# A change to a kernel

A Trainium2 kernel in Tile for eight cores. Each change is traced through the code before it is run; then its result is given, and at the end why.

## The inputs

From the reference program:

~~~python
D_MODEL = 1024
BATCH = 1
SEQ = 2048
DEPTH = 1
D_MIX = D_MODEL
D_POOL = D_MIX // 2
POOL_WINDOWS = (2, 4, 8, 16)
N_POOL_GROUPS = len(POOL_WINDOWS)
POOL_GROUP = D_POOL // N_POOL_GROUPS
D_CONV = D_MIX - D_POOL
CONV_WIDTH = 3
D_PROJ = D_POOL + 3 * D_CONV
N_EXPERTS = 16
N_EXPERT_GROUPS = 4
EXPERTS_PER_GROUP = N_EXPERTS // N_EXPERT_GROUPS
TOP_K = 2
D_EXPERT = D_MODEL // 2
EXPERT_BLOCK = 128
ALPHA = float((2 * DEPTH) ** 0.25)
BETA = float((8 * DEPTH) ** -0.25)
LN_EPS = 1e-5
kernel_name = "hybrid_pool_conv_grouped_moe_deepnorm"
_drawn_inputs = setup_float32
def setup_float32(seed: int = 0) -> dict:
    key = jax.random.key(0)
    ks = jax.random.split(key, 20)
    f32 = jnp.float32
    nrm = lambda k, shape: jax.random.normal(k, shape, f32)
    return {
        "x": nrm(ks[0], (BATCH, SEQ, D_MODEL)),
        "ln_in_g": 1.0 + 0.02 * nrm(ks[1], (D_MODEL,)),
        "ln_in_b": 0.02 * nrm(ks[2], (D_MODEL,)),
        "w_in": nrm(ks[3], (DEPTH, D_MODEL, D_PROJ)) * D_MODEL ** -0.5,
        "pool_w": nrm(ks[4], (DEPTH, N_POOL_GROUPS, POOL_GROUP, POOL_GROUP)) * POOL_GROUP ** -0.5,
        "pool_scale": 1.0 + 0.1 * nrm(ks[5], (DEPTH, D_POOL)),
        "conv_w": nrm(ks[6], (DEPTH, CONV_WIDTH, D_CONV)) * CONV_WIDTH ** -0.5,
        "conv_b": 0.02 * nrm(ks[7], (DEPTH, D_CONV)),
        "w_out": nrm(ks[8], (DEPTH, D_MIX, D_MODEL)) * (D_MIX ** -0.5 * BETA),
        "ln1_g": 1.0 + 0.02 * nrm(ks[9], (DEPTH, D_MODEL)),
        "ln1_b": 0.02 * nrm(ks[10], (DEPTH, D_MODEL)),
        "w_router": nrm(ks[11], (D_MODEL, N_EXPERTS)) * D_MODEL ** -0.5,
        "router_bias": 0.01 * nrm(ks[12], (N_EXPERTS,)),
        "exp_w1": nrm(ks[13], (DEPTH, N_EXPERTS, D_MODEL, D_EXPERT)) * D_MODEL ** -0.5,
        "exp_w3": nrm(ks[14], (DEPTH, N_EXPERTS, D_MODEL, D_EXPERT)) * D_MODEL ** -0.5,
        "exp_w2": nrm(ks[15], (DEPTH, N_EXPERTS, D_EXPERT, D_MODEL)) * (D_EXPERT ** -0.5 * BETA),
        "ln2_g": 1.0 + 0.02 * nrm(ks[16], (DEPTH, D_MODEL)),
        "ln2_b": 0.02 * nrm(ks[17], (DEPTH, D_MODEL)),
    }
def setup_float32(seed=0):
    import zlib
    import numpy as np
    out = dict(_drawn_inputs(seed))
    spreads = {}
    factors = {}
    for name, (base, spread) in spreads.items():
        noise = np.random.default_rng([zlib.crc32(name.encode()), seed]).standard_normal(out[name].shape)
        drawn = base * np.exp(spread * noise) if base else spread * noise
        out[name] = __import__('jax').numpy.asarray(drawn.astype(out[name].dtype))
    for name, factor in factors.items():
        out[name] = (out[name] * factor).astype(out[name].dtype)
    return out
def setup_inputs():
    return {k: jnp.asarray(v).astype(jnp.bfloat16) for k, v in setup_float32(0).items()}
~~~

## The kernel

This version passes the check below.

~~~python
import contextlib
import numpy as np
import concourse.bass as bass
from concourse import mybir
from concourse.replica_groups import get_cc_xor_peer_info
BF = mybir.dt.bfloat16
F32 = mybir.dt.float32
I32 = mybir.dt.int32
ALU = mybir.AluOpType
ACT = mybir.ActivationFunctionType
AX = mybir.AxisListType
G8 = [list(range(8))]
P = 128
D = 1024
T = 256
H = 16
TH = T + H
C = 48
NB = C // 16
SW = 8 * C + 2
NE = 16
DOWN = (4, 5, 0, 1, 2, 3)
ALPHA = float(2 ** 0.25)
EPS = 1e-5
WINS = (2, 4, 8, 16)
RSQRT_MAGIC = 1597463007.0
def input_shard_spec():
    return {}
def core_table():
    tab = np.zeros((8, P, 65), np.float32)
    for c in range(8):
        tab[c, :, 64] = 0.0 if c == 0 else 1.0
        for g, w in enumerate(WINS):
            for i in range(16):
                n = min(i + 1, w) if c == 0 else w
                tab[c, :, g * 16 + i] = 1.0 / n
    return tab
def const_tables():
    ident = np.eye(P, dtype=np.float32)
    su = np.triu(np.ones((P, P), np.float32), 1)
    ones = np.ones((P, P), np.float32)
    iota1 = np.tile(np.arange(1, C + 1, dtype=np.float32), (P, 1))
    tri = np.zeros((4, 4), np.float32)
    for e in range(4):
        for o in range(4):
            tri[e, o] = 1.0 if o < e else 0.0
    tri = np.tile(tri.reshape(1, 16), (P, 1))
    gk = np.tile(np.array([4, 3, 2, 1], np.float32), (P, 1))
    return np.concatenate([ident, su, ones, iota1, tri, gk], axis=1).astype(np.float32)
def kernel(tc, ins, outs):
    nc = tc.nc
    V = nc.vector
    out = outs[0]
    NCON = 3 * P + C + 20
    ctab = nc.inline_tensor(core_table(), name="core_tab")
    ktab = nc.inline_tensor(const_tables(), name="const_tab")
    with contextlib.ExitStack() as st:
        pw = st.enter_context(tc.sbuf_pool(name="wts", bufs=1))
        pc = st.enter_context(tc.sbuf_pool(name="consts", bufs=1))
        pa = st.enter_context(tc.sbuf_pool(name="acts", bufs=1))
        sb3 = st.enter_context(tc.sbuf_pool(name="stage", bufs=3))
        wk = st.enter_context(tc.sbuf_pool(name="work", bufs=2))
        pp = st.enter_context(tc.psum_pool(name="ps", bufs=2))
        x = ins["x"]
        xb = pa.tile([P, 6, D], BF, name="xb", tag="xb")
        xt = xb[:, 0:2]
        xn = xb[:, 2:4]
        xh = xb[:H, 4]
        xnh = xb[:H, 5]
        vec0 = pc.tile([16, P], BF, name="vec0")
        nc.sync.dma_start(out=vec0[0:8, :], in_=ins["ln_in_g"][:].rearrange("(k p) -> k p", p=P))
        nc.sync.dma_start(out=vec0[8:16, :], in_=ins["ln_in_b"][:].rearrange("(k p) -> k p", p=P))
        pid = nc.sync.partition_id()
        con = pc.tile([P, NCON], BF, name="con")
        nc.gpsimd.dma_start(out=con[:], in_=ktab[:, :])
        vecs = pc.tile([36, P], BF, name="vecs")
        row = 0
        for nm, n in (("ln1_g", 8), ("ln1_b", 8), ("pool_scale", 4), ("conv_w", 12), ("conv_b", 4)):
            a = ins[nm]
            if nm == "conv_w":
                src = a[0].rearrange("w (k p) -> (w k) p", p=P)
            else:
                src = a[0].rearrange("(k p) -> k p", p=P)
            nc.gpsimd.dma_start(out=vecs[row:row + n, :], in_=src)
            row += n
        ident = con[:, 0:P]
        su = con[:, P:2 * P]
        ones = con[:, 2 * P:3 * P]
        iota1 = con[:, 3 * P:3 * P + C]
        tri = con[:, 3 * P + C:3 * P + C + 16]
        gk = con[:, 3 * P + C + 16:3 * P + C + 20]
        idf = pc.tile([P, P], F32, name="idf")
        nc.sync.dma_start(out=xh, in_=x[0, bass.ds(((pid + 7) % 8) * T + (T - H), H), :])
        nc.sync.dma_start(out=xt[:, 0, :], in_=x[0, bass.ds(pid * T, P), :])
        nc.sync.dma_start(out=xt[:, 1, :], in_=x[0, bass.ds(pid * T + P, P), :])
        tab = pc.tile([P, 65], F32, name="tab")
        nc.sync.dma_start(out=tab[:], in_=ctab[bass.ds(pid, 1), :, :].rearrange("o p f -> p (o f)"))
        win = pw.tile([P, 8, 2048], BF, name="win", tag="big")
        wsrc = ins["w_in"][0].rearrange("(k p) f -> p k f", p=P)
        poolw = pc.tile([P, 4, P], BF, name="poolw")
        for lo in (0, 1536, 1024, 512):
            nc.sync.dma_start(out=win[:, :, lo:lo + 512], in_=wsrc[:, :, lo:lo + 512])
            if lo == 0:
                nc.sync.dma_start(out=poolw[:], in_=ins["pool_w"][0].rearrange("g c d -> c g d"))
        bc = {}
        def load_bc(nm):
            t_ = pc.tile([P, D], BF, name="bc_" + nm, tag="bc", bufs=3)
            a = ins[nm]
            a = a[:] if nm.startswith("ln_in") else a[0]
            nc.sync.dma_start(out=t_[:], in_=a.partition_broadcast(P))
            bc[nm] = t_
        load_bc("ln_in_g")
        load_bc("ln_in_b")
        wout = pw.tile([P, 8, D], BF, name="wout", tag="wout")
        for lo in (0, 512):
            nc.sync.dma_start(out=wout[:, :, lo:lo + 512], in_=ins["w_out"][0].rearrange("(k p) f -> p k f", p=P)[:, :, lo:lo + 512])
        wr = pc.tile([P, 8, NE], BF, name="wr")
        nc.sync.dma_start(out=wr[:], in_=ins["w_router"].rearrange("(k p) e -> p k e", p=P))
        rb = pc.tile([P, NE], BF, name="rb")
        nc.sync.dma_start(out=rb[:], in_=ins["router_bias"][:].partition_broadcast(P))
        w1 = [pw.tile([P, 8, 512], BF, name=f"w1_{j}") for j in range(2)]
        w3 = [pw.tile([P, 8, 512], BF, name=f"w3_{j}") for j in range(2)]
        w2 = [pw.tile([P, 4, D], BF, name=f"w2_{j}") for j in range(2)]
        load_bc("ln1_g")
        for j in range(2):
            if j == 1:
                load_bc("ln1_b")
            e = pid * 2 + j
            nc.sync.dma_start(out=w1[j][:], in_=ins["exp_w1"][0, bass.ds(e, 1)].rearrange("o (k p) f -> p (o k) f", p=P))
            nc.sync.dma_start(out=w3[j][:], in_=ins["exp_w3"][0, bass.ds(e, 1)].rearrange("o (k p) f -> p (o k) f", p=P))
            nc.sync.dma_start(out=w2[j][:], in_=ins["exp_w2"][0, bass.ds(e, 1)].rearrange("o (k p) f -> p (o k) f", p=P))
        load_bc("ln2_g")
        load_bc("ln2_b")
        one1 = pc.tile([1, P], F32, name="one1")
        V.memset(one1[:], 1.0)
        warm = pc.tile([1, 2], F32, name="warm")
        nc.scalar.activation(warm[:, 0:1], one1[:, 0:1], ACT.Exp)
        V.tensor_copy(idf[:], ident)
        R = [pp.tile([P, 512], F32, name=f"R{i}", tag=f"R{i}", bufs=1) for i in range(4)]
        Q = [pp.tile([P, 512], F32, name=f"Q{i}", tag=f"Q{i}", bufs=1) for i in range(2)]
        cnt = {"R": 0, "Q": 0}
        def nextR(ring=4, base=0):
            key = "R%d%d" % (ring, base)
            cnt[key] = cnt.get(key, 0) + 1
            return R[base + (cnt[key] - 1) % ring]
        def nextQ():
            cnt["Q"] += 1
            return Q[(cnt["Q"] - 1) % 2]
        def rsqrt_steps(rs, var, eps=EPS):
            v = wk.tile([P, 1], F32, name="rv")
            y = wk.tile([P, 1], F32, name="ry")
            a = wk.tile([P, 1], F32, name="ra")
            return (
                lambda: V.tensor_scalar(v[:], var, 256.0, 256.0 * eps, ALU.mult, ALU.add),
                lambda: V.tensor_scalar(y[:].bitcast(I32), v[:].bitcast(I32), -0.5, RSQRT_MAGIC, ALU.mult, ALU.add),
                lambda: V.scalar_tensor_tensor(a[:], y[:], v[:], y[:], ALU.mult, ALU.mult),
                lambda: V.scalar_tensor_tensor(y[:], a[:], -3.0, y[:], ALU.add, ALU.mult),
                lambda: V.scalar_tensor_tensor(a[:], y[:], v[:], y[:], ALU.mult, ALU.mult),
                lambda: V.scalar_tensor_tensor(rs, a[:], -12.0, y[:], ALU.add, ALU.mult),
            )
        v0T = pc.tile([P, 16], F32, name="v0T")
        vT = pc.tile([P, 36], F32, name="vT")
        hT = pa.tile([P, 8, TH], BF, name="hT")
        hres = [sb3.tile([P, D], F32, name=f"hres{t}", tag="st") for t in range(2)]
        mvi = pc.tile([P, 3, 2], F32, name="mvi")
        rsi = pc.tile([P, 3], F32, name="rsi")
        nmi = pc.tile([P, 3], F32, name="nmi")
        V.memset(mvi[:], 1.0)
        tv0 = pp.tile([P, 16], BF, name="tv0", tag="sm", bufs=2)
        nc.tensor.transpose(tv0[:], vec0[:, :], con[:16, 0:16])
        V.tensor_copy(v0T[:], tv0[:])
        for i in range(18):
            for lo in ((0, 256) if i < 4 else (0,)):
                nc.tensor.matmul(R[i % 4 if i < 4 else 3][:, lo:lo + 256], ident, con[:, 0:256], start=True, stop=True)
        halo_src = ((xt[:, 0, :], xn[:, 0, :], P, H), (xh, xnh, H, 0), (xt[:, 1, :], xn[:, 1, :], P, H + P))
        s6i = [wk.tile([P, 2, 6], F32, name="s6i") for _ in range(2)]
        tpi = {}
        def bn_in(i, q):
            V.bn_stats(s6i[i // 2][:, q, :], xt[:, i // 2, q * 512:(q + 1) * 512])
            if q == 1:
                V.bn_aggr(mvi[:, i, :], s6i[i // 2][:])
        def scale_steps(i):
            tail = lambda: V.scalar_tensor_tensor(nmi[:, i:i + 1], mvi[:, i, 0:1], -1.0, rsi[:, i:i + 1], ALU.mult, ALU.mult)
            return rsqrt_steps(rsi[:, i:i + 1], mvi[:, i, 1:2]) + ((tail,) if i != 1 else ())
        def norm_in(i):
            src, dst, p, lo = halo_src[i]
            hi_ = D if i == 1 else 512
            V.tensor_scalar(dst[:, 0:hi_], src[:, 0:hi_], mvi[:p, i, 0:1], rsi[:p, i:i + 1], ALU.subtract, ALU.mult)
            if i == 1:
                tp = Q[0][:].bitcast(BF)[:, 0:8 * H].rearrange("p (k n) -> p k n", n=H)
                tpi[i] = [tp]
                for k in range(8):
                    nc.tensor.transpose(tp[:, k, :], dst[:, k * P:(k + 1) * P], con[:p, 0:p])
                return
            nc.scalar.activation(dst[:, hi_:D], src[:, hi_:D], ACT.Identity, scale=rsi[:p, i:i + 1], bias=nmi[:p, i:i + 1])
            tpi[i] = [pp.tile([P, 4, P], BF, name="tp", tag="sm", bufs=2) for _ in range(2)]
            for k in range(8):
                nc.tensor.transpose(tpi[i][k // 4][:, k % 4, :], dst[:, k * P:(k + 1) * P], ident)
        def affine_in(i):
            src, dst, p, lo = halo_src[i]
            if i == 1:
                tp = tpi[i][0]
                th_ = wk.tile([P, 8, H], F32, name="th_", bufs=1)
                V.tensor_tensor(th_[:], tp[:, :, 0:H], v0T[:, 0:8].unsqueeze(2).to_broadcast([P, 8, H]), ALU.mult)
                V.tensor_tensor(th_[:], th_[:], v0T[:, 8:16].unsqueeze(2).to_broadcast([P, 8, H]), ALU.add)
                V.tensor_scalar(hT[:, :, 0:H], th_[:], tab[:, 64:65], None, ALU.mult)
                return
            for k in range(8):
                o_ = hT[:, k, lo:lo + p]
                tp = tpi[i][k // 4][:, k % 4, :]
                if k < 4:
                    V.tensor_scalar(o_, tp, v0T[:, k:k + 1], v0T[:, 8 + k:9 + k], ALU.mult, ALU.add)
                else:
                    nc.scalar.activation(o_, tp, ACT.Identity, scale=v0T[:, k:k + 1], bias=v0T[:, 8 + k:9 + k])
        def residual_in(t):
            i = 2 * t
            nc.gpsimd.tensor_scalar(hres[t][:], xt[:, t, :], mvi[:, i, 0:1], rsi[:, i:i + 1], ALU.subtract, ALU.mult)
            nc.gpsimd.tensor_tensor(hres[t][:], hres[t][:], bc["ln_in_g"][:], ALU.mult)
            nc.gpsimd.tensor_tensor(hres[t][:], hres[t][:], bc["ln_in_b"][:], ALU.add)
        nmh = pc.tile([H, 1], F32, name="nmh")
        nc.scalar.activation(xnh, xh, ACT.Identity, scale=-1.0 / (32 * D), accum_out=nmh[:, 0:1])
        nc.scalar.activation(xnh, xh, ACT.Square, scale=1.0 / 32, bias=nmh[:, 0:1], accum_out=mvi[:H, 1, 1:2])
        nc.scalar.activation(mvi[:H, 1, 0:1], nmh[:, 0:1], ACT.Identity, scale=-32.0)
        with tc.manual_schedule(engines={mybir.EngineType.DVE}):
            bn_in(0, 0)
            bn_in(0, 1)
            for pair in zip(scale_steps(0), scale_steps(1) + (lambda: None,)):
                for step in pair:
                    step()
            norm_in(0)
            norm_in(1)
            affine_in(0)
            affine_in(1)
            bn_in(2, 0)
            bn_in(2, 1)
            for step in scale_steps(2):
                step()
            norm_in(2)
            affine_in(2)
        tv = pp.tile([P, 36], BF, name="tv", tag="sm", bufs=2)
        nc.tensor.transpose(tv[:], vecs[:, :], con[:36, 0:36])
        V.tensor_copy(vT[:], tv[:])
        vS = [pa.tile([P, TH], F32, name=f"vS{g}") for g in range(4)]
        zS = [pa.tile([P, TH], F32, name=f"zS{g}") for g in range(4)]
        catT = [pa.tile([P, 8, P], BF, name=f"catT{t}") for t in range(2)]
        def span(t):
            return (0, H + P) if t == 0 else (H + P, TH)
        def proj(ct, lo, hi):
            ps = nextR(2, 0 if lo < P else 2)
            for k in range(8):
                nc.tensor.matmul(ps[:, 0:hi - lo], win[:, k, ct * P:(ct + 1) * P], hT[:, k, lo:hi], start=(k == 0), stop=(k == 7))
            return ps
        pls = {}
        def pool_group(t, g):
            lo, hi = span(t)
            ps = proj(g, lo, hi)
            nc.scalar.copy(vS[g][:, lo:hi], ps[:, 0:hi - lo])
            b0 = t * P
            v = vS[g][:, b0:b0 + H + P]
            cur = v
            W = H + P
            for l in range(g + 1):
                sh = 1 << l
                lo_ = 2 * sh - 1
                nx = wk.tile([P, W], F32, name=f"s{l % 2}")
                V.tensor_tensor(nx[:, lo_:W], cur[:, lo_:W], cur[:, lo_ - sh:W - sh], ALU.add)
                cur = nx
            pl = wk.tile([P, P], BF, name="pl", bufs=7)
            V.scalar_tensor_tensor(pl[:], cur[:, H:W], 1.0 / WINS[g], v[:, H:W], ALU.mult, ALU.subtract)
            if t == 0:
                tm = wk.tile([P, H], F32, name="tm")
                V.tensor_tensor(tm[:], cur[:, H:2 * H], tab[:, g * 16:(g + 1) * 16], ALU.mult)
                V.tensor_tensor(pl[:, 0:H], tm[:], v[:, H:2 * H], ALU.subtract)
            pls[t, g] = pl
        def pool_mix(t, g):
            mx = nextR(2, 2 * t)
            nc.tensor.matmul(mx[:, 0:P], poolw[:, g, :], pls[t, g][:], start=True, stop=True)
            nc.scalar.activation(catT[t][:, g, :], mx[:, 0:P], ACT.Identity, scale=vT[:, 16 + g:17 + g])
        def conv_u(t, j):
            lo, hi = span(t)
            pu = proj(12 + j, lo, hi)
            nc.scalar.copy(zS[j][:, lo:hi], pu[:, 0:hi - lo])
        def conv_z(t, j):
            lo, hi = span(t)
            pz = proj(8 + j, lo, hi)
            V.tensor_tensor(zS[j][:, lo:hi], zS[j][:, lo:hi], pz[:, 0:hi - lo], ALU.mult)
        def conv_out(t, j):
            c0 = H + t * P
            z = zS[j]
            y = wk.tile([P, P], F32, name="y")
            nc.scalar.activation(y[:], z[:, c0:c0 + P], ACT.Identity, scale=vT[:, 28 + j:29 + j], bias=vT[:, 32 + j:33 + j])
            V.scalar_tensor_tensor(y[:], z[:, c0 - 1:c0 + P - 1], vT[:, 24 + j:25 + j], y[:], ALU.mult, ALU.add)
            V.scalar_tensor_tensor(y[:], z[:, c0 - 2:c0 + P - 2], vT[:, 20 + j:21 + j], y[:], ALU.mult, ALU.add)
            pb = proj(4 + j, c0, c0 + P)
            V.tensor_tensor(catT[t][:, 4 + j, :], y[:], pb[:, 0:P], ALU.mult)
        def each(f, t):
            for j in range(4):
                f(t, j)
        g32 = pc.tile([P, 8, NE], F32, name="g32")
        nc.gpsimd.tensor_tensor(g32[:], wr[:], vT[:, 0:8].unsqueeze(2).to_broadcast([P, 8, NE]), ALU.mult)
        b1b = pc.tile([P, 8], BF, name="b1b")
        nc.gpsimd.tensor_copy(b1b[:], vT[:, 8:16])
        bwr = pc.tile([1, NE], F32, name="bwr")
        def router_bias():
            pbw = pp.tile([P, NE], F32, name="pbw", tag="sm", bufs=2)
            for k in range(8):
                nc.tensor.matmul(pbw[0:1, :], b1b[:, k:k + 1], wr[:, k, :], start=(k == 0), stop=(k == 7))
            V.tensor_copy(bwr[:], pbw[0:1, :])
        x1 = [pa.tile([P, D], BF, name=f"x1_{t}") for t in range(2)]
        h1 = x1
        gate = [pa.tile([P, NE], F32, name=f"gate{t}") for t in range(2)]
        PA = [[pa.tile([P, 8, C], BF, name=f"PA{t}{j}") for j in range(2)] for t in range(2)]
        CT = [[pa.tile([P, NB, P], BF, name=f"CT{t}{j}") for j in range(2)] for t in range(2)]
        RX = [[None, None], [None, None]]
        rr = [None, None]
        def ln_scale(s6):
            mv = wk.tile([P, 2], F32, name="mv")
            V.bn_aggr(mv[:], s6[:])
            rs = wk.tile([P, 1], F32, name="rs")
            for step in rsqrt_steps(rs[:], mv[:, 1:2]):
                step()
            nm = wk.tile([P, 1], F32, name="nm")
            V.scalar_tensor_tensor(nm[:], mv[:, 0:1], -1.0, rs[:], ALU.mult, ALU.mult)
            return mv, rs, nm
        def out_proj_step(t, hf, pm, k):
            nc.tensor.matmul(pm[:], catT[t][:, k, :], wout[:, k, hf * 512:(hf + 1) * 512], start=(k == 0), stop=(k == 7))
        def out_proj(t, hfs=range(2)):
            pms = []
            for hf in hfs:
                pm = nextQ()
                for k in range(8):
                    out_proj_step(t, hf, pm, k)
                pms.append(pm)
            return pms
        def keep_warm(k):
            nc.tensor.matmul(R[0][:, 0:256], ident, con[:, 0:256], start=True, stop=True)
        s6s = {}
        def ln_1_half(t, hf, pm):
            r = rr[t] = hres[t]
            if hf == 0:
                s6s[t] = wk.tile([P, 2, 6], F32, name="s6l")
            sl = slice(hf * 512, (hf + 1) * 512)
            V.scalar_tensor_tensor(r[:, sl], r[:, sl], ALPHA, pm[:], ALU.mult, ALU.add)
            V.bn_stats(s6s[t][:, hf, :], r[:, sl])
        def ln_1(t):
            r = rr[t]
            mv, rs, nm = ln_scale(s6s[t])
            last = V.tensor_scalar(r[:, 0:512], r[:, 0:512], mv[:, 0:1], rs[:, :], ALU.subtract, ALU.mult)
            nc.scalar.activation(r[:, 512:D], r[:, 512:D], ACT.Identity, scale=rs[:, :], bias=nm[:, :])
            return last
        def ln_1_h1(t):
            nc.gpsimd.tensor_tensor(h1[t][:], rr[t][:], bc["ln1_g"][:], ALU.mult)
            nc.gpsimd.tensor_tensor(h1[t][:], h1[t][:], bc["ln1_b"][:], ALU.add)
        RS = [None, None]
        RK = [None, None]
        nt = pa.tile([1, 6], I32, name="nt")
        nf = pa.tile([1, 6], F32, name="nf")
        over = pc.tile([1, 1], I32, name="over")
        SX = {}
        x1Ts = {}
        def route_turn(t, q):
            if q == 0:
                x1Ts[t] = wk.tile([P, 8, P], F32, name="x1T", tag="xo", bufs=1)
            tx = pp.tile([P, 4, P], F32, name="tx", tag="sm", bufs=2)
            for k in range(4):
                nc.tensor.transpose(tx[:, k, :], rr[t][:, (4 * q + k) * P:(4 * q + k + 1) * P], idf[:])
            (V.tensor_copy if q == 0 else nc.scalar.copy)(x1Ts[t][:, 4 * q:4 * q + 4], tx[:])
        def route_logits(t, between):
            plg = pp.tile([P, NE], F32, name="plg", tag="sm", bufs=2)
            nc.tensor.matmul(plg[:], one1[:, :], bwr[:, :], start=True, stop=False)
            for k in range(8):
                between(k)
                nc.tensor.matmul(plg[:], x1Ts[t][:, k, :], g32[:, k, :], start=False, stop=(k == 7))
            return plg
        def route_choose(t, plg):
            rt = lambda shape, nm, dt=F32: wk.tile(shape, dt, name=nm, bufs=1)
            mx = rt([P, 1], "mx")
            V.tensor_reduce(mx[:], plg[:], AX.X, ALU.max, negate=True)
            ex = rt([P, NE], "ex")
            sm = rt([P, 1], "smx")
            nc.scalar.activation(ex[:], plg[:], ACT.Exp, bias=mx[:], accum_out=sm[:])
            V.reciprocal(sm[:], sm[:])
            pr = wk.tile([P, NE], F32, name="pr", bufs=2)
            V.tensor_scalar(pr[:], ex[:], sm[:], None, ALU.mult)
            sel = rt([P, NE], "sel")
            V.tensor_tensor(sel[:], pr[:], rb[:], ALU.add)
            s4 = sel[:].rearrange("p (g e) -> p g e", e=4)
            pairs = rt([P, 4, 6], "pairs")
            V.tensor_tensor(pairs[:, :, 0:3], s4[:, :, 0:3], s4[:, :, 1:4], ALU.add)
            V.tensor_tensor(pairs[:, :, 3:5], s4[:, :, 0:2], s4[:, :, 2:4], ALU.add)
            V.tensor_tensor(pairs[:, :, 5:6], s4[:, :, 0:1], s4[:, :, 3:4], ALU.add)
            gs = rt([P, 4], "gs")
            V.tensor_reduce(gs[:], pairs[:], AX.X, ALU.max)
            oth = s4.unsqueeze(2).to_broadcast([P, 4, 4, 4])
            own = s4.unsqueeze(3).to_broadcast([P, 4, 4, 4])
            cmp = rt([P, 4, 4, 4], "cmp")
            V.tensor_tensor(cmp[:], oth, own, ALU.is_gt)
            ceq = rt([P, 4, 4, 4], "ceq")
            V.tensor_tensor(ceq[:], oth, own, ALU.is_equal)
            gm = rt([P, 1], "gm")
            V.tensor_reduce(gm[:], gs[:], AX.X, ALU.max)
            ceqf = ceq[:].rearrange("p g e o -> p g (e o)")
            V.tensor_tensor(ceqf, ceqf, tri.unsqueeze(1).to_broadcast([P, 4, 16]), ALU.mult)
            V.scalar_tensor_tensor(gs[:], gs[:], gm[:], gk, ALU.is_equal, ALU.mult)
            V.tensor_tensor(cmp[:], cmp[:], ceq[:], ALU.add)
            gm2 = rt([P, 1], "gm2")
            V.tensor_reduce(gm2[:], gs[:], AX.X, ALU.max)
            nb = rt([P, 4, 4], "nb")
            V.tensor_reduce(nb[:], cmp[:], AX.X, ALU.add)
            V.tensor_scalar(gs[:], gs[:], gm2[:], None, ALU.is_equal)
            mg = rt([P, 4, 4], "mg")
            V.tensor_scalar(mg[:], nb[:], 2.0, None, ALU.is_lt)
            M = wk.tile([P, NE], BF, name="M", bufs=2)
            V.tensor_tensor(M[:].rearrange("p (g e) -> p g e", e=4), mg[:], gs[:].unsqueeze(2).to_broadcast([P, 4, 4]), ALU.mult)
            RS[t] = pr, M
        def route_rank(t):
            pr, M = RS[t]
            rt = lambda shape, nm, dt=F32: wk.tile(shape, dt, name=nm, bufs=1)
            prk = pp.tile([P, 2, NE], F32, name="prk", tag="sm", bufs=2)
            nc.tensor.matmul(prk[:, 0, :], su, M[:], start=True, stop=True)
            nc.tensor.matmul(prk[:, 1, :], ones, M[:], start=True, stop=True)
            rk = RK[t] = wk.tile([P, NE], BF, name="rk")
            V.scalar_tensor_tensor(rk[:], prk[:, 0, :], 1.0, M[:], ALU.add, ALU.mult)
            rkv = rk[:].rearrange("p (r j) -> p r j", j=2)
            cnv = prk[:, 1, :].rearrange("p (r j) -> p r j", j=2)
            for j in range(2):
                last = V.tensor_tensor(PA[t][j][:], iota1.unsqueeze(1).to_broadcast([P, 8, C]), rkv[:, :, j].unsqueeze(2).to_broadcast([P, 8, C]), ALU.is_equal)
                SX[t, j] = sb3.tile([P, 8, SW], BF, name=f"SX{t}{j}", tag="st")
                nc.scalar.copy(SX[t, j][:, :, 8 * C:SW], cnv)
            V.tensor_reduce(nf[:, 3 * t + 2:3 * t + 3], prk[0:1, 1, :], AX.X, ALU.max)
            if t == 1:
                V.tensor_tensor(nf[:, 2:3], nf[:, 2:3], nf[:, 5:6], ALU.max)
                V.tensor_scalar(over[:], nf[:, 2:3], -float(C), 0.0, ALU.add, ALU.max)
            return last
        def dispatch(t, j, ks):
            for k in ks:
                if (t, j) != (1, 1):
                    bank = nextR()
                elif k < 6:
                    bank = nextQ()
                else:
                    bank = pp.tile([P, 512], F32, name="pds", tag="sm", bufs=2)
                pd = bank[:, 0:8 * C]
                nc.tensor.matmul(pd, x1[t][:, k * P:(k + 1) * P], PA[t][j][:].rearrange("p r c -> p (r c)"), start=True, stop=True)
                o_ = SX[t, j][:, :, k * C:(k + 1) * C]
                pv = pd.rearrange("p (r c) -> p r c", c=C)
                if k in ((), (4, 5, 6, 7), (1, 3, 6), (1, 3, 6))[2 * t + j]:
                    V.tensor_copy(o_, pv)
                else:
                    nc.scalar.copy(o_, pv)
        def dispatch_send(t, j):
            if t == 1 and j == 1:
                RX[t][j] = gath[:, 1].rearrange("p r d -> p (r d)")[:, 0:8 * SW].rearrange("p (r f) -> p r f", r=8)
            else:
                RX[t][j] = pa.tile([P, 8, SW], BF, name=f"RX{t}{j}", tag="rx", bufs=3)[:]
            with tc.collective(replica_groups=G8, shared_outs=[RX[t][j]], sems=1) as cc:
                (recv,) = cc.sems
                cc.remote_dma_broadcast_einops(RX[t][j], SX[t, j][:], remote_sem=recv, rearrange="R p S f -> S p R f")
                cc.wait_inc(recv, 16, acquire=[RX[t][j]])
        def gates(t, after=None):
            pr, M = RS[t]
            rt = lambda shape, nm, dt=F32: wk.tile(shape, dt, name=nm, bufs=1)
            pmk = rt([P, NE], "pmk")
            first = V.tensor_tensor(pmk[:], pr[:], M[:], ALU.mult)
            if after is not None:
                nodep(first, after)
            den = rt([P, 1], "den")
            V.tensor_reduce(den[:], pmk[:], AX.X, ALU.add)
            V.reciprocal(den[:], den[:])
            V.tensor_scalar(gate[t][:], pmk[:], den[:], 1.0 / ALPHA, ALU.mult, ALU.mult)
        def combine_weights(t):
            gv = gate[t][:].rearrange("p (r j) -> p r j", j=2)
            for j in range(2):
                PG = wk.tile([P, NB, 8, 16], BF, name="PG")
                V.tensor_tensor(PG[:].rearrange("p b r a -> p r b a"), PA[t][j][:].rearrange("p r (b a) -> p r b a", a=16), gv[:, :, j].unsqueeze(2).unsqueeze(3).to_broadcast([P, 8, NB, 16]), ALU.mult)
                pt = pp.tile([P, NB, P], BF, name="pt", tag="sm", bufs=2)
                for b in range(NB):
                    nc.tensor.transpose(pt[:, b], PG[:, b].rearrange("p r a -> p (r a)"), ident)
                V.tensor_copy(CT[t][j][:], pt[:])
        each(pool_group, 0)
        each(conv_u, 0)
        each(conv_z, 0)
        residual_in(0)
        each(pool_mix, 0)
        each(conv_out, 0)
        pms0 = out_proj(0)
        with tc.high_priority():
            for hf in range(2):
                ln_1_half(0, hf, pms0[hf])
            ln_1(0)
        ln_1_h1(0)
        each(pool_group, 1)
        each(conv_u, 1)
        each(conv_z, 1)
        residual_in(1)
        router_bias()
        each(pool_mix, 1)
        each(conv_out, 1)
        gath = pw.tile([P, 2, 8, D], BF, name="gath", tag="big")
        RY = [None, None]
        zero = {}
        for t in range(2):
            RY[t] = (pw.tile([P, 2, NB, D], BF, name="RY0", tag="wout") if t == 0 else
                     pa.tile([P, 2, NB, D], BF, name="RY1", tag="xb"))
        k_ = {v: nc.tensor.to_reg(v) for v in (1, 8, C, SW)}
        rest = (k_[1], k_[1])
        def nodep(inst, on):
            tc.add_manual_dep(inst.ins, on.ins.name, mybir.DependencyInfo(mybir.DependencyClass.NoSync, mybir.DependencyReason.DATA), reason="shape register")
        SR = {}
        def expert_sizes(t):
            V.tensor_reduce(nf[:, 3 * t:3 * t + 2], RX[t][0][0:1, :, 8 * C:SW].rearrange("p r c -> p c r"), AX.X, ALU.max)
            sized = V.tensor_scalar(nt[:, 3 * t:3 * t + 3], nf[:, 3 * t:3 * t + 3], 2.0, float(C), ALU.max, ALU.min)
            _, ns = nc.values_load_multi_w_load_instructions(nt[0:1, 3 * t:3 * t + 3], engines=[mybir.EngineType.PE], min_val=2, max_val=C, skip_runtime_bounds_check_because="clamped to 2..C by the instruction above")
            for j in range(2):
                n = ns[j]
                u = 2 * t + j
                sr = [nc.tensor.shape_register(3 * u + i) for i in range(3)]
                SR[t, j] = sr, nc.tensor.move_shape(sr, [
                    [(k_[1], n), (k_[SW], k_[8]), rest, rest],
                    [(k_[1], n), (k_[C], k_[8]), rest, rest],
                    [(k_[1], (n + 31) // 64 * 510 + 2), rest, rest, rest]])
            sr = nc.tensor.shape_register(12 + t)
            SR[t] = sr, nc.tensor.move_shape([sr], [[(k_[1], (ns[2] + 31) // 64 * 510 + 2), rest, rest, rest]])
            return sized
        hids = {}
        def expert_up(t, j, hts):
            u = 2 * t + j
            X = RX[t][j]
            sr, ms = SR[t, j]
            if u not in hids:
                hids[u] = wk.tile([P, 4, NB, 8, 16], BF, name="hid")
            hid = hids[u]
            for ht in hts:
                hs = slice(ht * P, (ht + 1) * P)
                p1, p3 = (nextR()[:, 0:8 * C].rearrange("p (r c) -> p r c", c=C) for _ in range(2))
                for pt, w in ((p1, w1), (p3, w3)):
                    for k in range(8):
                        mm = nc.tensor.matmul(pt.shape_from_register(sr[1]), w[j][:, k, hs], X[:, :, k * C:(k + 1) * C].shape_from_register(sr[0]), start=(k == 0), stop=(k == 7))
                        nodep(mm, ms)
                th = wk.tile([P, 8, C], F32, name="th")
                nc.scalar.activation(th[:], p1, ACT.Silu)
                last = V.tensor_tensor(hid[:, ht].rearrange("p b r a -> p r b a"), th[:].rearrange("p r (b a) -> p r b a", a=16), p3.rearrange("p r (b a) -> p r b a", a=16), ALU.mult)
            return last
        SY = {}
        spare = {}
        def expert_down(t, j, groups, cols=None):
            u = 2 * t + j
            hid = hids[u]
            sr, ms = SR[t, j]
            if u not in SY:
                SY[u] = sb3.tile([P, NB, D], BF, name=f"SY{t}{j}", tag="st")
            for g in groups:
                b, hf = g // 2, g % 2
                sl = slice(hf * 512, (hf + 1) * 512) if cols is None or b == 2 else cols
                if b == 2:
                    bank = spare[u, hf] = nextR()
                elif sl.start == 512 and sl.stop == 768 and b == 1:
                    bank = spare[u, 0]
                else:
                    bank = nextQ()
                py = bank[:, 0:sl.stop - sl.start]
                for k in range(4):
                    lhsT = hid[:, k, b].rearrange("p r a -> p (r a)")
                    if b == 2:
                        mm = nc.tensor.matmul(py.shape_from_register(sr[2]), lhsT, w2[j][:, k, sl].shape_from_register(sr[2]), start=(k == 0), stop=(k == 3))
                        nodep(mm, ms)
                    else:
                        nc.tensor.matmul(py, lhsT, w2[j][:, k, sl], start=(k == 0), stop=(k == 3))
                if (t, j) == (1, 1):
                    w = (sl.stop - sl.start) // 2
                    for lo, copy in ((0, nc.scalar.copy), (w, V.tensor_copy)):
                        copy(SY[u][:, b, sl.start + lo:sl.start + lo + w], py[:, lo:lo + w])
                else:
                    (V.tensor_copy if hf == 1 and u == 0 else nc.scalar.copy)(SY[u][:, b, sl], py)
        def expert_send(t, j):
            dst = RY[t][:, j]
            with tc.collective(replica_groups=G8, shared_outs=[dst], sems=1) as cc:
                (recv,) = cc.sems
                cc.remote_dma_broadcast_einops(dst, SY[2 * t + j][:], remote_sem=recv, rearrange="R (S a) b c -> S (R a) b c")
                cc.wait_inc(recv, 16, acquire=[dst])
        def expert_down_send(t, j, parts):
            dst = [RY[t][:, j, :, cols] for _, cols in parts]
            with tc.collective(replica_groups=G8, shared_outs=dst, sems=len(parts)) as cc:
                for i, (groups, cols) in enumerate(parts):
                    expert_down(t, j, groups, cols)
                    cc.remote_dma_broadcast_einops(dst[i], SY[2 * t + j][:, :, cols], remote_sem=cc.sems[i], rearrange="R (S a) b c -> S (R a) b c")
                for i in range(len(parts)):
                    cc.wait_inc(cc.sems[i], 16, acquire=[dst[i]])
        def overflow(top):
            with tc.If(top > 0, preferred_fallthrough_block=False):
                hh = wk.tile([P, 8, 2, P], BF, name="hh", tag="xo", bufs=1)
                hx = wk.tile([P, 4, 2, P], BF, name="hx", tag="hid")
                fac = wk.tile([P, 2, NE], F32, name="fac", bufs=1)
                for t in range(2):
                    for q in range(2):
                        tx = pp.tile([P, 4, P], BF, name="txh", tag="sm", bufs=2)
                        for k in range(4):
                            nc.tensor.transpose(tx[:, k, :], h1[t][:, (4 * q + k) * P:(4 * q + k + 1) * P], ident)
                        V.tensor_copy(hh[:, 4 * q:4 * q + 4, t, :], tx[:])
                    V.tensor_scalar(fac[:, t, :], RK[t][:], float(C) + 0.5, None, ALU.is_gt)
                    V.tensor_tensor(fac[:, t, :], fac[:, t, :], gate[t][:], ALU.mult)
                wg = gath[:, 0].rearrange("p r d -> p (r d)")
                a1, a3 = (wg[:, lo:lo + 4096].rearrange("p (k f) -> p k f", f=512) for lo in (0, 4096))
                a2 = wg[:, 0:4096].rearrange("p (k f) -> p k f", f=D)
                with tc.For_i(0, NE) as e:
                    nc.sync.dma_start(out=a1, in_=ins["exp_w1"][0, bass.ds(e, 1)].rearrange("o (k p) f -> p (o k) f", p=P))
                    nc.sync.dma_start(out=a3, in_=ins["exp_w3"][0, bass.ds(e, 1)].rearrange("o (k p) f -> p (o k) f", p=P))
                    for ht in range(4):
                        hs = slice(ht * P, (ht + 1) * P)
                        p1, p3 = (nextR()[:, 0:2 * P] for _ in range(2))
                        for pt, w in ((p1, a1), (p3, a3)):
                            for k in range(8):
                                nc.tensor.matmul(pt, w[:, k, hs], hh[:, k].rearrange("p t n -> p (t n)"), start=(k == 0), stop=(k == 7))
                        th = wk.tile([P, 2 * P], F32, name="thx", tag="th")
                        nc.scalar.activation(th[:], p1, ACT.Silu)
                        V.tensor_tensor(hx[:, ht].rearrange("p t n -> p (t n)"), th[:], p3, ALU.mult)
                    nc.sync.dma_start(out=a2, in_=ins["exp_w2"][0, bass.ds(e, 1)].rearrange("o (k p) f -> p (o k) f", p=P))
                    for t in range(2):
                        for hf in range(2):
                            sl = slice(hf * 512, (hf + 1) * 512)
                            py = nextQ()
                            for k in range(4):
                                nc.tensor.matmul(py[:], hx[:, k, t, :], a2[:, k, sl], start=(k == 0), stop=(k == 3))
                            V.scalar_tensor_tensor(h1[t][:, sl], py[:], fac[:, t, bass.ds(e, 1)], h1[t][:, sl], ALU.mult, ALU.add)
        pfs = {}
        def combine(t, js, hfs=range(2)):
            for hf in hfs:
                if (t, hf) not in pfs:
                    pfs[t, hf] = nextR()
                pf = pfs[t, hf]
                if 0 in js:
                    nc.tensor.matmul(pf[:], ident, h1[t][:, hf * 512:(hf + 1) * 512], start=True, stop=False)
                for j in js:
                    for b in (2, 0, 1):
                        y = RY[t][:, j, b, hf * 512:(hf + 1) * 512]
                        if b == 2:
                            mm = nc.tensor.matmul(pf[:].shape_from_register(SR[t][0]), CT[t][j][:, b, :], y.shape_from_register(SR[t][0]), start=False, stop=False)
                            nodep(mm, SR[t][1])
                        else:
                            if (t, j, hf) == (1, 1, 1):
                                continue
                            nc.tensor.matmul(pf[:], CT[t][j][:, b, :], y, start=False, stop=(j == 1 and b == 1))
                if (t, hf) == (1, 1) and 1 in js:
                    for lo in (0, 256):
                        for b in range(2):
                            nc.tensor.matmul(pf[:, lo:lo + 256], CT[t][1][:, b, :], RY[t][:, 1, b, 512 + lo:768 + lo], start=False, stop=(lo == 256 and b == 1))
        def send_to_rank0(cc, recv, dst, src, rows):
            for arm in tc.SwitchCoreId([mybir.EngineType.Pool, mybir.EngineType.SP], n=128):
                r = arm.logical % 8
                if r == 0:
                    n = sum(bin(get_cc_xor_peer_info(arm.logical ^ q, q, node_id_4=arm.node_id_4).peer_dma_mask).count("1") for q in range(1, 8))
                    cc.wait_entry_barrier(synchronizes=[dst])
                    cc.wait_inc(recv, n, acquire=[dst])
                    nc.sync.dma_start(out=rows[:, 0], in_=src)
                    nc.sync.dma_start(out=rows[:, 1:8], in_=dst[:, 1:8])
                else:
                    to = get_cc_xor_peer_info(arm.logical, r, node_id_4=arm.node_id_4)
                    cc.remote_dma(dst[:, r], src, remote_sem=recv, pid=to.peer_pid, routing_id=to.peer_routing_id, dma_engine_mask=to.peer_dma_mask)
        def finish_half(t):
            parts = (2, 4)[t]
            W = D // parts
            s6 = wk.tile([P, 2, 6], F32, name="s6")
            for hf in range(2):
                V.bn_stats(s6[:, hf, :], pfs[t, hf][:])
            mv = wk.tile([P, 2], F32, name="mv")
            V.bn_aggr(mv[:], s6[:])
            xo = wk.tile([P, D], BF, name="xo", tag="xo", bufs=1)
            rs = wk.tile([P, 1], F32, name="rs")
            def scaled(q):
                sl, lo = slice(q * W, (q + 1) * W), q * W % 512
                return V.scalar_tensor_tensor(xo[:, sl], pfs[t, q * W // 512][:, lo:lo + W], mv[:, 0:1], bc["ln2_g"][:, sl], ALU.subtract, ALU.mult)
            steps = rsqrt_steps(rs[:], mv[:, 1:2], EPS / ALPHA ** 2)
            for i, step in enumerate(steps):
                last = step()
                if i == 0:
                    scaled(0)
            orow = out[0].rearrange("(r t p) f -> t p r f", p=P, t=2)[t]
            with tc.collective(replica_groups=G8, shared_outs=[gath[:, t]], sems=parts, stream=f"rank0_{t}") as cc:
                for q in range(parts):
                    sl = slice(q * W, (q + 1) * W)
                    if q > 0:
                        nodep(scaled(q), last)
                    last = V.scalar_tensor_tensor(xo[:, sl], xo[:, sl], rs[:, :], bc["ln2_b"][:, sl], ALU.mult, ALU.add)
                    send_to_rank0(cc, cc.sems[q], gath[:, t, :, sl], xo[:, sl], orow[:, :, sl])
        with tc.manual_schedule(engines={mybir.EngineType.PE}):
            with tc.manual_schedule(engines={mybir.EngineType.DVE, mybir.EngineType.Pool}):
                with tc.high_priority():
                    route_turn(0, 0)
                    route_turn(0, 1)
                route_choose(0, route_logits(0, keep_warm))
                pms1 = out_proj(1, (0,))
                pms1.append(nextQ())
                for k in range(3):
                    out_proj_step(1, 1, pms1[1], k)
                route_rank(0)
                ln_1_half(1, 0, pms1[0])
                for k in range(3, 8):
                    out_proj_step(1, 1, pms1[1], k)
                ln_1_half(1, 1, pms1[1])
                dispatch(0, 0, range(8))
                dispatch_send(0, 0)
                ln_1(1)
                dispatch(0, 1, range(6))
                route_turn(1, 0)
                dispatch(0, 1, (6, 7))
                dispatch_send(0, 1)
                route_turn(1, 1)
                ln_1_h1(1)
                plg1 = route_logits(1, keep_warm)
                expert_sizes(0)
                route_choose(1, plg1)
            expert_up(0, 0, (0, 1))
            route_rank(1)
            upped = expert_up(0, 0, (2, 3))
            for t in range(2):
                gates(t, upped)
            for q in range(4):
                dispatch(1, 0, (2 * q, 2 * q + 1))
                expert_down(0, 0, (q,))
            dispatch_send(1, 0)
            expert_down(0, 0, (4, 5))
            expert_send(0, 0)
            combine_weights(0)
            for q in range(3):
                expert_up(0, 1, (q,))
                dispatch(1, 1, (2 * q, 2 * q + 1))
            dispatch(1, 1, (6, 7))
            dispatch_send(1, 1)
            top = nc.values_load(over[0:1, 0:1], min_val=0, max_val=P - C, skip_runtime_bounds_check_because="a count of at most 128 tokens less C")
            expert_up(0, 1, (3,))
            overflow(top)
            expert_down(0, 1, DOWN)
            expert_sizes(1)
            expert_send(0, 1)
            expert_up(1, 0, range(4))
            combine(0, range(2))
            finish_half(0)
            expert_down(1, 0, DOWN)
            expert_send(1, 0)
            combine_weights(1)
            expert_up(1, 1, range(4))
            combine(1, (0,), (0,))
            expert_down_send(1, 1, (((4, 0, 2), slice(0, 512)), ((5, 1, 3), slice(512, 768)), ((1, 3), slice(768, D))))
            combine(1, (0,), (1,))
            combine(1, (1,))
            finish_half(1)
~~~

## The check

Each version is built for the chip and then run in the instruction-level simulator with its race detector on. The run must end, and the outputs must be finite and agree with the reference within bounds. A version can fail by a data race, a semaphore race, a deadlock, NaN or inf, wrong values, a read of memory that it has not written, or a refusal by the build. The simulator fills memory that was never written with NaN and refuses most reads of bytes that still belong to an earlier tile. Tile gives a tile its slot at its first write; tiles of one tag take their slots in the order in which the code first writes them, while other ready work may be reordered; a deadlock over slots is found when the kernel is built. The race detector takes semaphore waits and drains, with what follows from them, as order. Queue order serves between TensorE's matmuls and transposes, except in the row-tile case below; on another engine it does not order a compute instruction's write after an earlier compute instruction's read, whatever the distance. It also counts as data races, when nothing orders them, two engines on one PSUM bank and 32-partition quadrant, reads included; two matmuls from different row tiles of one tiling mode into one bank and quadrant; and two Pool instructions in which different Q7 cores both read or both write the same 16 partitions, the cores being counted from each operand's start partition. A wait on an engine's compute instruction covers its earlier compute instructions. Most reads of SBUF or PSUM bytes last written under another tensor's name are refused, padding included.

## Change 1, to the kernel above

~~~diff
--- before.py
+++ after.py
@@ -15,11 +15,11 @@
 T = 256
 H = 16
 TH = T + H
-C = 48
+C = 16
 NB = C // 16
 SW = 8 * C + 2
 NE = 16
-DOWN = (4, 5, 0, 1, 2, 3)
+DOWN = (0, 1)
 ALPHA = float(2 ** 0.25)
 EPS = 1e-5
 WINS = (2, 4, 8, 16)
@@ -631,7 +631,7 @@
                 if 0 in js:
                     nc.tensor.matmul(pf[:], ident, h1[t][:, hf * 512:(hf + 1) * 512], start=True, stop=False)
                 for j in js:
-                    for b in (2, 0, 1):
+                    for b in (0,):
                         y = RY[t][:, j, b, hf * 512:(hf + 1) * 512]
                         if b == 2:
                             mm = nc.tensor.matmul(pf[:].shape_from_register(SR[t][0]), CT[t][j][:, b, :], y.shape_from_register(SR[t][0]), start=False, stop=False)
@@ -639,11 +639,11 @@
                         else:
                             if (t, j, hf) == (1, 1, 1):
                                 continue
-                            nc.tensor.matmul(pf[:], CT[t][j][:, b, :], y, start=False, stop=(j == 1 and b == 1))
+                            nc.tensor.matmul(pf[:], CT[t][j][:, b, :], y, start=False, stop=(j == 1 and b == 0))
                 if (t, hf) == (1, 1) and 1 in js:
                     for lo in (0, 256):
-                        for b in range(2):
-                            nc.tensor.matmul(pf[:, lo:lo + 256], CT[t][1][:, b, :], RY[t][:, 1, b, 512 + lo:768 + lo], start=False, stop=(lo == 256 and b == 1))
+                        for b in range(1):
+                            nc.tensor.matmul(pf[:, lo:lo + 256], CT[t][1][:, b, :], RY[t][:, 1, b, 512 + lo:768 + lo], start=False, stop=(lo == 256 and b == 0))
         def send_to_rank0(cc, recv, dst, src, rows):
             for arm in tc.SwitchCoreId([mybir.EngineType.Pool, mybir.EngineType.SP], n=128):
                 r = arm.logical % 8
@@ -700,7 +700,7 @@
                 dispatch(0, 0, range(8))
                 dispatch_send(0, 0)
                 ln_1(1)
-                dispatch(0, 1, range(6))
+                dispatch(0, 1, range(2))
                 route_turn(1, 0)
                 dispatch(0, 1, (6, 7))
                 dispatch_send(0, 1)
@@ -716,9 +716,8 @@
                 gates(t, upped)
             for q in range(4):
                 dispatch(1, 0, (2 * q, 2 * q + 1))
-                expert_down(0, 0, (q,))
+                if q < 2: expert_down(0, 0, (q,))
             dispatch_send(1, 0)
-            expert_down(0, 0, (4, 5))
             expert_send(0, 0)
             combine_weights(0)
             for q in range(3):
@@ -740,7 +739,7 @@
             combine_weights(1)
             expert_up(1, 1, range(4))
             combine(1, (0,), (0,))
-            expert_down_send(1, 1, (((4, 0, 2), slice(0, 512)), ((5, 1, 3), slice(512, 768)), ((1, 3), slice(768, D))))
+            expert_down_send(1, 1, (((0,), slice(0, 512)), ((1,), slice(512, 768)), ((1,), slice(768, D))))
             combine(1, (0,), (1,))
             combine(1, (1,))
             finish_half(1)
~~~

### Trace

**Step 1, the hunks.**
1. `C = 48` becomes 16, so `NB = 1` and `SW = 130`. This resizes PA, CT, SX, RX, PG, hid, SY, RY, `con` and the shape registers. `DOWN` becomes `(0, 1)`.
2. `combine`: the block loop becomes `(0,)`.
3. `combine`: the closing `stop` flag moves to `b == 0`, and the split tail loops over `range(1)`.
4. `dispatch(0, 1, range(6))` becomes `range(2)`. This touches SX[0,1] (tag `st`) and the R banks.
5. `expert_down(0, 0, (q,))` runs only for q < 2, and the call with `(4, 5)` goes. This touches SY[0] and the Q and R banks.
6. `expert_down_send(1, 1, ...)` loses groups 4, 2, 5 and 3. This touches SY[3] and RY[1].

**Step 2, the constant tables.** `NCON = 3 * P + C + 20` gives 420. `const_tables` concatenates 128 + 128 + 128 + 16 + 16 + 4 = 420 columns. `iota1` is columns 384 to 400, `tri` 400 to 416 and `gk` 416 to 420. The widths agree, because the table and every slice are built from C.

**Step 3, routing with 16 slots.** Each tile has 128 tokens with two choices over 16 experts, a mean of 16 per expert. Does a smaller C drop tokens? `over` is the maximum count minus 16, clamped at 0, and `overflow(top)` handles ranks above 16 through `float(C) + 0.5`. `iota1` runs from 1 to 16, so PA holds no one for rank 17 or more. The two sets complement each other, and the bound `P - C` = 112 holds for the count. The overflow branch is now very likely taken, but that alone does not drop tokens.

**Step 4, the shapes downstream.** In `dispatch`, `pd = bank[:, 0:8 * C]` is 128 fp32 columns, 512 bytes, within one bank. PG is `[P, 1, 8, 16]`, and PA's rearrangement with `(b a)`, a=16, gives b=1. `hid` is `[P, 4, 1, 8, 16]`, with lhsT 128 columns at b=0. The tag `hid` also holds `hx`, now the larger at 2048 bytes against 1024; it is sized to the larger tile. RX[1,1] takes 8*130 = 1040 elements of `gath[:, 1]`, which has 8192. Nothing overruns, and the space shrinks overall.

**Step 5, the shape registers.** n is clamped to 2..16. The rows are `[(1, n), (130, 8)]` for X and `[(1, n), (16, 8)]` for p1 and p3. Both fit the operands of 16 by 8. The third register, and `SR[t]`, are still moved, but no printed matmul uses them, since b is never 2. The passing build already clamps PSUM reads to whole `p1`, so columns past n are read from banks written earlier; R was warmed over columns 0 to 511 by banks i < 4 (lo 0 and 256), and all of 0:128 has been written under R's own names. No unwritten PSUM there.

**Step 6, combine.** For t=0 and hf=0 the sequence is the ident matmul (start), j=0 b=0 (stop False), then j=1 b=0 (stop True). For (t, hf) = (1, 1) the j=1 matmul is skipped by `continue`, and the tail issues lo=0 and lo=256, both b=0, the last with stop. The Trainium skill's PSUM page says that `last_mm` has no observable effect on the hardware and that `first_mm` clears the whole bank. Only the ident matmul starts, so all later ones add. The sum is complete.

**Step 7, expert_down.** q=0 and q=1 give b=0, hf=0 and hf=1, so SY[0][:, 0, :] gets both halves before `expert_send(0, 0)`. `DOWN = (0, 1)` does the same for units 1 and 2. For unit 3: group 0 with columns 0:512, group 1 with 512:768, group 1 again with 768:1024. The `spare` line needs `b == 1`, so it is not reached and all three use `nextQ`. All 1024 columns are written before they are sent. RY's single block is filled.

**Step 8, dispatch(0, 1).** Is the argument a count of blocks of C, or something else? In `dispatch` k indexes the model dimension: `x1[t][:, k * P:(k + 1) * P]`, with D/P = 8, and it writes `o_ = SX[t, j][:, :, k * C:(k + 1) * C]`. Eight values of k are needed whatever C is. The changed calls run `range(2)` and then `(6, 7)`. With C = 16 they write columns 0:32 and 96:128 of each r. `route_rank(0)` writes columns 128:130 by `nc.scalar.copy(SX[t, j][:, :, 8 * C:SW], cnv)`. Columns 32:96 (k = 2, 3, 4, 5) have no writer.

**Step 9, the reader.** `dispatch_send(0, 1)` broadcasts `SX[t, j][:]`, all 130 columns of each of the 8 r. What lies in the missing bytes? Tag `st` has three slots, and its first writes go hres0, hres1, SX00, SX01. The first three fill the slots, so SX01 takes one freed by an hres tile. Per r, the gap is bytes 260r + 64 to 260r + 192, the last ending at 2012, inside the 4096 bytes that hres wrote. The bytes still belong to the earlier tile, and the simulator refuses such a read. Nothing between `route_rank(0)` and `dispatch_send(0, 1)` closes the gap: `dispatch(0, 0, range(8))` writes SX[0, 0], another tile.

**Step 10, the remaining order.** The other dispatch calls still cover 0..7: (0,0) by `range(8)`, (1,0) by four pairs, (1,1) by three pairs and `(6, 7)`. The first writes of tag `st` keep their order (SX10, SX11, then SY00, SY01), so no new cycle over slots appears. The removed matmuls carried no hand-written wait.

**Step 11, weighing.** The resizing looks consistent, and no build refusal or deadlock shows. The shortened `range(2)` treats model-dimension blocks as capacity blocks and leaves half of SX[0,1]'s payload unwritten, and the send reads it on every schedule, before experts or overflow for that unit matter. The forecast is a refused read of an earlier tile's bytes at `dispatch_send(0, 1)`. If the bytes were let through, wrong values or NaN would follow, but the refusal is met first.

Verdict before the run: it reads memory that it has not written, or goes out of bounds (chance of passing: 3 in 100).

### Result

The version read memory that it had not written, or went out of bounds.

~~~text
concourse.bass_interp.WorkerFailure: Worker process crashed during simulation: 1 (exit code 1)
Worker 1 raised RuntimeError: Attempt to read data for sbuf tensor SX01_904 (id: 147) accessed memory that's potentially conflicting with
- hres0_184 (line 164, id: 34)
~~~

## Trying a fix

Steps 8 and 9 found it: `SX01_904` (id 147) is SX[0,1], and `hres0_184` (id 34, line 164) is the tile whose slot it took in tag `st`. Worker 1 reports the send's read of columns 32:96, left unwritten by `range(2)`; k = 2 to 5 must return.

~~~diff
--- before.py
+++ after.py
@@ -701,5 +701,5 @@
                 dispatch_send(0, 0)
                 ln_1(1)
-                dispatch(0, 1, range(2))
+                dispatch(0, 1, range(6))
                 route_turn(1, 0)
                 dispatch(0, 1, (6, 7))
~~~

With `range(6)` and `(6, 7)`, all eight model blocks fill columns 0:128 and the counts fill 128:130, so the send reads only written bytes. The other dispatch calls are already complete. The space total and first-write order stay. The main risk was hidden before: counts above 16 now make the overflow branch run, with its loop beside pending collectives. Its ranks complement the 16 slots, so a pass is more likely than not. Chance of passing: 72 in 100.

The patched version passed the check.

The run confirms that the restored k = 2 to 5 close the gap, with `C = 16` and the shorter `expert_down` lists kept; the patched version was not run on a chip. The patch cures the fault and gives up only the cut to `range(2)`. "counts above 16 now make the overflow branch run" is a forecast that no printed result shows: the pass reports neither the counts nor whether the branch ran.

## Why change 1 failed

The rule is the check's: the simulator refuses most reads of bytes that still belong to an earlier tile. Before the change `range(6)` and `(6, 7)` together gave `dispatch` every `k` from 0 to 7, so the tile was whole before the send, whatever `C` was.

A chip would be harmed (not run): `expert_up(0, 1, ...)` contracts over all eight `k`, so stale bits of the earlier tile would enter the expert's result.

The trace in hindsight. Step 8 decided it, reading `k` as a model-dimension index with eight needed values; step 9 found the reader and the earlier tile. Both hold. The trace left open which `hres` tile had held the slot, and the message settles it. The patched version keeps `C = 16`, the single-block `combine` and the shortened `expert_down` lists, and its pass shows no fault in them under the simulator.

To carry over. When a capacity constant is shrunk and loop ranges are cut to match, check for each loop whether its index counts capacity blocks or another dimension, and that the writes still cover everything a whole-tile send reads.
